# A change to a kernel

A Trainium2 kernel in Tile. Each change is traced through the code before it is run; then its result is given, and at the end why.

## The inputs

From the reference program:

~~~python
D_MODEL = 1024
BATCH = 1
SEQ = 256
DEPTH = 2
MEM_LEN = 256
HEAD_DIM = 64
SELF_WIDTH = 3 * D_MODEL // 4
N_MOBA_HEADS = SELF_WIDTH // HEAD_DIM
N_DIFF_HEADS = SELF_WIDTH // (2 * HEAD_DIM)
N_MEM_HEADS = 4
MEM_WIDTH = N_MEM_HEADS * HEAD_DIM
A_IN = 3 * SELF_WIDTH + MEM_WIDTH
B_IN = SELF_WIDTH + MEM_WIDTH
D_FF = 4 * D_MODEL
MOBA_BLOCK = 256
MOBA_TOPK = 3
Q_BLOCK = 128
MOBA_Q_CHUNK = 32
ROPE_THETA = 10000.0
EPS = 1e-6
NEG = -1e30
N_A_LAYERS = DEPTH // 2
N_B_LAYERS = DEPTH - N_A_LAYERS
N_HEADS = 16
HEAD_DIM_2 = D_MODEL // N_HEADS
D_FF_2 = ((8 * D_MODEL // 3 + 127) // 128) * 128
CONV_WIDTH = 3
CHUNK = 64
N_A_LAYERS_2 = DEPTH // 2
N_B_LAYERS_2 = DEPTH - N_A_LAYERS_2
RMS_EPS = 1e-6
FORGET_BIAS = 3.0
_drawn_inputs = setup_inputs
def setup_inputs(seed=0):
    out = dict(first_inputs(seed))
    for name, value in second_inputs(seed + 1).items():
        if name != "x":
            out[name + "_2"] = value
    return out
def setup_inputs(seed=0):
    import zlib
    import numpy as np
    out = dict(_drawn_inputs(seed))
    spreads = {}
    factors = {'a_lambda': 4.633,
     'a_subln': 2.685,
     'a_mem_norm': 8.0,
     'kv_norm': 6.894,
     'b_norm_attn': 8.0,
     'b_mem_norm': 8.0,
     'b_norm_mlp': 3.401,
     'fox_pre_g_2': 2.785}
    for name, (base, spread) in spreads.items():
        noise = np.random.default_rng([zlib.crc32(name.encode()), seed]).standard_normal(out[name].shape)
        drawn = base * np.exp(spread * noise) if base else spread * noise
        out[name] = __import__('jax').numpy.asarray(drawn.astype(out[name].dtype))
    for name, factor in factors.items():
        out[name] = (out[name] * factor).astype(out[name].dtype)
    return out
~~~

## The kernel

This version passes the check below.

~~~python
import math
from contextlib import ExitStack
import numpy as np
import concourse.bass as bass
import concourse.tile as tile
from concourse import mybir
F32 = mybir.dt.float32
F32R = mybir.dt.float32r
AF = mybir.ActivationFunctionType
ALU = mybir.AluOpType
PSUM = bass.MemoryType.PSUM
S, D, P = 256, 1024, 128
NT = S // P
KC = D // P
SELF_W = 768
F1 = 4 * D
F2 = ((8 * D // 3 + 127) // 128) * 128
H2 = 16
NEG = -1e30
EPS = 1e-6
LAM_INIT = 0.8 - 0.6 * math.exp(-0.3 * 0)
C_ID = 0
C_COS = C_ID + P
C_SIN = C_COS + 128
C_MASK = C_SIN + 128
C_STRICT = C_MASK + 256
C_TRI = C_STRICT + 256
C_ONE = C_TRI + P
C_N = C_ONE + 256
def const_table():
    c = np.zeros((P, C_N), np.float32)
    i = np.arange(P)
    c[:, C_ID:C_ID + P] = np.eye(P)
    half = 32
    inv = (1.0 / (np.float32(10000.0) ** (np.arange(half, dtype=np.float32) / half))).astype(np.float32)
    ang = np.arange(S, dtype=np.float32)[:, None] * inv[None, :]
    cos, sin = np.cos(ang).astype(np.float32), np.sin(ang).astype(np.float32)
    for t in range(NT):
        cc, ss = cos[t * P:(t + 1) * P], sin[t * P:(t + 1) * P]
        ct, st = np.concatenate([cc, cc], 1), np.concatenate([-ss, ss], 1)
        o = t * 64
        c[:, C_COS + o:C_COS + o + 64] = ct
        c[:, C_SIN + o:C_SIN + o + 64] = st
    c[:, C_MASK + P:C_MASK + 2 * P] = np.where(i[None, :] <= i[:, None], 0.0, NEG)
    c[:, C_STRICT + P:C_STRICT + 2 * P] = np.where(i[None, :] < i[:, None], 0.0, NEG)
    c[:, C_TRI:C_TRI + P] = np.where(i[:, None] <= i[None, :], 1.0, 0.0)
    c[:, C_ONE:C_ONE + 256] = 1.0
    return c
def body(ctx, tc, d, out):
    nc = tc.nc
    mm = nc.tensor.matmul
    act = nc.scalar.activation
    V = nc.vector
    cst = ctx.enter_context(tc.tile_pool(name="cst", bufs=1))
    wp = ctx.enter_context(tc.tile_pool(name="wp", bufs=1))
    ap_ = ctx.enter_context(tc.tile_pool(name="act", bufs=1))
    sm = ctx.enter_context(tc.tile_pool(name="sm", bufs=4))
    pp = ctx.enter_context(tc.tile_pool(name="pp", bufs=1, space=PSUM))
    O_BUFS = 2
    W_BUFS, RAW_BUFS, A_BUFS, T_BUFS, E_BUFS = 8, 3, 6, 3, 5
    nc.scalar.preload_act_table_set("natural_log_exp_and_others")
    def t512(name):
        return ap_.tile([P, 512], F32, name=name, tag="ev", bufs=E_BUFS)
    def a512(name, tag="at"):
        return ap_.tile([P, 512], F32, name=name, tag=tag, bufs=A_BUFS if tag == "at" else T_BUFS)
    def o256():
        return ap_.tile([P, 256], F32, name="on", tag="on", bufs=O_BUFS)
    def acc_tile(i=0):
        tag = ("acc", "pt", "po")[i]
        return pp.tile([P, 512], F32, name="acc", tag=tag, bufs=1 if i else 2)
    def tp_tile(tag="ht"):
        return pp.tile([P, 4, P], F32, name="tp", tag=tag, bufs=2 if tag == "ht" else 1)
    def sc_tile():
        return pp.tile([P, 512], F32, name="sc", tag="sc", bufs=2)
    def bc_row(ap1d, n):
        return bass.AP(tensor=ap1d.tensor, offset=ap1d.offset, ap=[[0, P], [1, n]])
    def gbc(ap1d):
        g = ap_.tile([P, D], F32, name="gb", tag="gb", bufs=1)
        with tc.issue_after(pows[3].ins):
            nc.gpsimd.dma_start(g, bc_row(ap1d, D))
        return g
    mem = ap_.tile([P, NT, D], F32, name="mem", tag="vt", bufs=1)
    x = cst.tile([P, NT, D], F32, name="x")
    con = cst.tile([P, C_N], F32, name="con")
    gr0, gr1 = t512("gr0"), t512("gr1")
    early = ["b_mem_norm", "a_norm_attn"]
    late = ["a_norm_mlp", "kv_norm", "b_norm_attn", "b_norm_mlp", "sb_pre_g_2", "kv_norm_g_2", "fox_pre_g_2",
            ("ffn_pre_g_2", 0), ("ffn_pre_g_2", 1)]
    def vec(n):
        if isinstance(n, tuple):
            return d[n[0]][n[1]]
        a = d[n]
        return a if len(a.shape) == 1 else a[0]
    def load_rows(dst, src, t):
        for c in range(2):
            cs = slice(c * 512, (c + 1) * 512)
            nc.sync.dma_start(dst[:, t, cs], src[0, t * P:(t + 1) * P, cs])
    load_rows(mem, d["mem"], 0)
    nc.scalar.dma_start(con[:, :P], d["con"][:, :P])
    nc.gpsimd.dma_start(gr0[:KC, :P], vec("a_mem_norm").rearrange("(c p) -> c p", p=P))
    ident = con[:, C_ID:C_ID + P]
    junk = cst.tile([P, 512], mybir.dt.bfloat16, name="junk")
    mhalf = cst.tile([P, 8], F32, name="mhalf")
    V.memset(mhalf, -0.5)
    gain = {}
    def to_columns(rows, n, dst):
        tp = tp_tile()
        nc.tensor.transpose(tp[:, 0, :n], rows[:n, :P], ident[:n, :n])
        V.tensor_copy(dst, tp[:, 0, :n])
    def gain_columns(rows, names, tag):
        g = cst.tile([P, len(names) * KC], F32, name=tag)
        to_columns(rows, len(names) * KC, g)
        for i, n in enumerate(names):
            gain[n] = g[:, i * KC:(i + 1) * KC]
    def load(kcs, segs):
        n = sum(s[2] for s in segs)
        r = wp.tile([P, 2048], F32, name="raw", tag="raw", bufs=RAW_BUFS)
        rv = r[:, :len(kcs) * n].rearrange("p (k n) -> p k n", n=n)
        o = 0
        for w, c0, m, _ in segs:
            wv = w.rearrange("(k p) n -> p k n", p=P)
            nc.sync.dma_start(rv[:, :, o:o + m], wv[:, kcs[0]:kcs[-1] + 1, c0:c0 + m])
            o += m
        return rv
    def split(rv, kcs, segs):
        K, n = rv.shape[1], rv.shape[2]
        per = 1 if n > 512 else 2
        res = []
        for k0 in range(0, K, per):
            k1 = min(K, k0 + per)
            hi = wp.tile([P, 1024], F32R, name="whi", tag="whi", bufs=W_BUFS)
            lo = wp.tile([P, 1024], F32R, name="wlo", tag="wlo", bufs=W_BUFS)
            hv = hi[:, :(k1 - k0) * n].rearrange("p (k n) -> p k n", n=n)
            lv = lo[:, :(k1 - k0) * n].rearrange("p (k n) -> p k n", n=n)
            if segs[0][3] is None:
                act(hv, rv[:, k0:k1], AF.Copy)
                V.tensor_tensor(lv, rv[:, k0:k1], hv.bitcast(F32), op=ALU.subtract)
            else:
                for k in range(k0, k1):
                    o = 0
                    for i, (_, _, m, g) in enumerate(segs):
                        if i + 1 < len(segs) and segs[i + 1][3] is g:
                            continue
                        e = sum(s[2] for s in segs[:i + 1])
                        gk = g[:, kcs[k]:kcs[k] + 1]
                        act(hv[:, k - k0, o:e], rv[:, k, o:e], AF.Copy, scale=gk)
                        V.scalar_tensor_tensor(lv[:, k - k0, o:e], rv[:, k, o:e], gk,
                                               hv[:, k - k0, o:e].bitcast(F32), op0=ALU.mult, op1=ALU.subtract)
                        o = e
            for k in range(k0, k1):
                res.append((hv[:, k - k0], lv[:, k - k0]))
        return res
    def weights(segs, between=None, after=()):
        pieces = [(0, 4), (4, 8)] if between is None else [(0, 2), (2, 4), (4, 8)]
        raw = []
        for a, b in pieces:
            kcs = list(range(a, b))
            raw.append((load(kcs, segs), kcs, segs))
            if between is not None and a == 0:
                between()
        with ExitStack() as order:
            for i in after:
                order.enter_context(tc.issue_after(i.ins))
            return [h for r in raw for h in split(*r)]
    def rows(w, k):
        segs = [(w, 0, D, None)]
        return split(load([k, k + 1], segs), [k, k + 1], segs)
    def mm3(acc, a, b, start, stop):
        mm(acc, lhsT=a[0], rhs=b[0], start=start, stop=False)
        mm(acc, lhsT=a[0], rhs=b[1], start=False, stop=False)
        mm(acc, lhsT=a[1], rhs=b[0], start=False, stop=stop)
    pows = []
    def power(ms, n):
        r = sm.tile([P, n], F32, name="rstd", bufs=6)
        pows.append(nc.gpsimd.tensor_tensor(r, ms, mhalf[:, :n], op=ALU.pow))
        return r
    def rstd_of(ss, n, width, scale):
        ms = sm.tile([P, n], F32, name="ms")
        q = scale ** -2
        V.tensor_scalar(ms, ss, q / width, q * EPS, op0=ALU.mult, op1=ALU.add)
        return power(ms, n)
    def row_rstd(lo, hi):
        ss = sm.tile([P, 2], F32, name="ss")
        for c, src in enumerate((lo, hi)):
            act(junk, src, AF.Square, accum_out=ss[:, c:c + 1])
        m0 = sm.tile([P, 1], F32, name="m0")
        V.tensor_scalar(m0, ss[:, 0:1], 1.0 / D, EPS, op0=ALU.mult, op1=ALU.add)
        ms = sm.tile([P, 1], F32, name="ms1")
        V.scalar_tensor_tensor(ms, ss[:, 1:2], 1.0 / D, m0, op0=ALU.mult, op1=ALU.add)
        return power(ms, 1)
    def x_rstd(t, src=None):
        src = x if src is None else src
        return row_rstd(src[:, t, :512], src[:, t, 512:])
    def yT_tiles():
        y = ap_.tile([P, KC, 2, S], F32R, name="yT", tag="yT", bufs=2)
        return y[:, :, 0], y[:, :, 1], y
    def to_T(dst, t, y, c0, g=None):
        n = y.shape[1] // P
        tp = tp_tile()
        for i in range(n):
            nc.tensor.transpose(tp[:, i, :], y[:, i * P:(i + 1) * P], ident)
        ts = slice(t * P, (t + 1) * P)
        if g is None:
            h, l = dst[0][:, c0:c0 + n, ts], dst[1][:, c0:c0 + n, ts]
            last = (act(h, tp[:, :n], AF.Copy),
                    V.tensor_tensor(l, tp[:, :n], h.bitcast(F32), op=ALU.subtract))
        else:
            for i in range(n):
                h, l = dst[0][:, c0 + i, ts], dst[1][:, c0 + i, ts]
                gk = g[:, c0 + i:c0 + i + 1]
                last = (act(h, tp[:, i], AF.Copy, scale=gk),
                        V.scalar_tensor_tensor(l, tp[:, i], gk, h.bitcast(F32), op0=ALU.mult, op1=ALU.subtract))
        return last
    def row_T(dst, t, xt, g=None, scale=None):
        for c in range(2):
            y = xt[:, c * 512:(c + 1) * 512]
            if scale is not None:
                ys = t512("y")
                V.tensor_scalar(ys, y, scale, None, op0=ALU.mult)
                y = ys
            last = to_T(dst, t, y, 4 * c, g)
        return last
    def tslice(yT, k, t):
        return (yT[0][:, k, t * P:(t + 1) * P], yT[1][:, k, t * P:(t + 1) * P])
    def mm_rows(acc, yT, t, ws):
        for k in range(KC):
            h = tslice(yT, k, t)[0]
            mm(acc, lhsT=h, rhs=ws[k][0], start=k == 0, stop=False)
            mm(acc, lhsT=h, rhs=ws[k][1], start=False, stop=False)
        for k in range(KC):
            mm(acc, lhsT=tslice(yT, k, t)[1], rhs=ws[k][0], start=False, stop=k == KC - 1)
    def proj(yT, segs, evac, ws=None):
        projs(yT, [(segs, evac)], None if ws is None else [ws])
    def projs(yT, parts, ws=None, after=()):
        if ws is None:
            ws = [weights(segs, after=after if i else ()) for i, (segs, _) in enumerate(parts)]
        for t in range(NT):
            for (segs, evac), w in zip(parts, ws):
                acc = acc_tile()[:, :sum(s[2] for s in segs)]
                mm_rows(acc, yT, t, w)
                evac(t, acc)
    def columns_T(acc, yT, ws, o):
        for k in range(KC):
            mm3(acc, tuple(h[:, o:o + P] for h in ws[k]), (yT[0][:, k, :], yT[1][:, k, :]), k == 0, k == KC - 1)
    def along_rows(rs):
        tp = tp_tile()
        for t in range(NT):
            nc.tensor.transpose(tp[:, t, :], rs[t].to_broadcast([P, P]), ident)
        R = cst.tile([P, S], F32, name="R", tag="R")
        V.tensor_copy(R, tp[:, :NT])
        return R
    def eighth(r):
        r8 = sm.tile([P, 1], F32, name="r8")
        V.tensor_scalar(r8, r, 0.125, None, op0=ALU.mult)
        return r8
    def rope(acc, t, r, dst):
        n = acc.shape[1]
        h = n // 64
        a = acc.rearrange("p (h s e) -> p h s e", s=2, e=32)
        cb, sb = C_COS + t * 64, C_SIN + t * 64
        cos = con[:, cb:cb + 64][:, None, :].to_broadcast([P, h, 64])
        t1, t2 = t512("rp1")[:, :n], t512("rp2")[:, :n]
        t2v = t2.rearrange("p (h s e) -> p h s e", s=2, e=32)
        V.scalar_tensor_tensor(t1.rearrange("p (h e) -> p h e", e=64), acc.rearrange("p (h e) -> p h e", e=64), r,
                               cos, op0=ALU.mult, op1=ALU.mult)
        for s in range(2):
            sn = con[:, sb + 32 * s:sb + 32 * s + 32][:, None, :].to_broadcast([P, h, 32])
            V.scalar_tensor_tensor(t2v[:, :, s], a[:, :, 1 - s], r, sn, op0=ALU.mult, op1=ALU.mult)
        V.tensor_tensor(dst, t1, t2, op=ALU.add)
    def heads_T(z, dst, t, p0):
        n = z.shape[1] // P
        tp = tp_tile()
        for i in range(n):
            nc.tensor.transpose(tp[:, i, :], z[:, i * P:(i + 1) * P], ident)
        act(dst[p0 // 4][:, p0 % 4:p0 % 4 + n, t * P:(t + 1) * P], tp[:, :n], AF.Copy)
    def scores(qs, ks, t, nk):
        n = len(qs[0])
        svs = [pairs(sc_tile(), nk, n) for _ in qs]
        for i in range(n):
            for sv, q, k in zip(svs, qs, ks):
                mm(sv[:, i], lhsT=q[i][:, t * P:(t + 1) * P], rhs=k[i][:, :nk], start=True, stop=True)
        return svs
    def row_scores(qT, kT, pr, t, nk, n=2):
        def heads(x):
            return [[x[pr // 4][c * 64:(c + 1) * 64, pr % 4 + j] for j in range(n)] for c in range(2)]
        return scores(heads(qT), heads(kT), t, nk)
    def pairs(tile_, nk, n=2):
        return tile_[:, :n * nk].rearrange("p (c k) -> p c k", c=n)
    def softmax_p(sv, causal, nk):
        n = sv.shape[1]
        p = pairs(a512("e"), nk, n)
        sums = sm.tile([P, n], F32, name="sums")
        nm = sm.tile([P, n], F32, name="nm")
        if causal:
            m = con[:, C_MASK + 256 - nk:C_MASK + 256]
            src = p
            for c in range(n):
                V.tensor_tensor_reduce(out=src[:, c], in0=sv[:, c], in1=m, scale=1.0, scalar=-3.0e38,
                                       op0=ALU.add, op1=ALU.max, accum_out=nm[:, c:c + 1])
        else:
            V.tensor_reduce(out=nm, in_=sv, op=ALU.max, axis=mybir.AxisListType.X)
            src = sv
        nn = sm.tile([P, n], F32, name="nn")
        V.tensor_scalar(nn, nm, -1.0, None, op0=ALU.mult)
        for c in range(n):
            act(p[:, c], src[:, c], AF.Exp, bias=nn[:, c:c + 1], accum_out=sums[:, c:c + 1])
        r = sm.tile([P, n], F32, name="rs")
        V.reciprocal(r, sums)
        return p, r
    def blocks_T(blocks):
        n = len(blocks)
        tp = tp_tile("pt")
        for i, b in enumerate(blocks):
            nc.tensor.transpose(tp[:, i, :], b, ident)
        pT = a512("pT", "pT")[:, :n * P].rearrange("p (n k) -> p n k", k=P)
        act(pT, tp[:, :n], AF.Copy)
        return pT
    def soft(sv, causal, nk):
        p, r = softmax_p(sv, causal, nk)
        for c in range(sv.shape[1]):
            V.tensor_scalar(p[:, c], p[:, c], r[:, c:c + 1], None, op0=ALU.mult)
        return p
    def weights_T(p, nk):
        return blocks_T([p[:, c, b * P:(b + 1) * P] for c in range(p.shape[1]) for b in range(nk // P)])
    def out_T(oT, t, o, c0):
        n = o.shape[1]
        h, l = (oT[i][:, c0:c0 + n, t * P:(t + 1) * P] for i in range(2))
        act(h, o, AF.Copy)
        V.tensor_tensor(l, o, h.bitcast(F32), op=ALU.subtract)
    def stick(sv, causal, nk):
        n = sv.shape[1]
        a, b = pairs(a512("ka"), nk, n), pairs(a512("kb"), nk, n)
        m = con[:, C_STRICT + 256 - nk:C_STRICT + 256][:, None, :].to_broadcast([P, n, nk])
        one = con[:, C_ONE:C_ONE + nk]
        V.tensor_tensor(a, sv, m, op=ALU.add)
        act(b, a, AF.Abs)
        act(b, b, AF.Exp, scale=-1.0)
        act(b, b, AF.Ln, bias=1.0)
        V.scalar_tensor_tensor(b, a, 0.0, b, op0=ALU.max, op1=ALU.add)
        for c in range(n):
            V.tensor_tensor_scan(out=b[:, c, ::-1], data0=one, data1=b[:, c, ::-1], initial=0.0,
                                 op0=ALU.mult, op1=ALU.add)
        V.tensor_tensor(a, a, b, op=ALU.subtract)
        act(a, a, AF.Exp)
        return a
    def quad(qT, kT, vcol, pr, t, causal, oT, c0, weigh=soft, n=2):
        nk = (t + 1) * P if causal else S
        nb = nk // P
        pTs = [weights_T(weigh(sv, causal, nk), nk) for sv in row_scores(qT, kT, pr, t, nk, n)]
        o = tp_tile("ht")
        for j in range(n):
            for b in range(nb):
                for c in range(2):
                    mm(o[c * 64:(c + 1) * 64, j], lhsT=vcol(b, 2 * (pr + j) + c), rhs=pTs[c][:, j * nb + b],
                       start=b == 0, stop=b == nb - 1)
        out_T(oT, t, o[:, :n], c0)
    def qk_tiles():
        return ([ap_.tile([P, 4, S], F32, name="qT", tag=f"q{i}", bufs=1) for i in range(2)],
                [ap_.tile([P, 4, S], F32, name="kT", tag=f"k{i}", bufs=1) for i in range(2)],
                ap_.tile([P, NT, D], F32, name="vt", tag="vt", bufs=1))
    def copy_to(dst, acc, scale):
        act(dst, acc, AF.Copy, scale=scale)
    class OutProj:
        def __init__(self, oT, w, order):
            self.oT, self.w, self.order, self.ws = oT, w, order, {}
        def run(self, t):
            a = [acc_tile(c + 1 if t else 0) for c in range(2)]
            todo = [(k, c) for k in self.order[:4] for c in range(2)] + [(k, c) for c in range(2) for k in self.order[4:]]
            for k, c in todo:
                if k not in self.ws:
                    k2 = k // 2 * 2
                    self.ws[k2], self.ws[k2 + 1] = rows(self.w, k2)
                b = tuple(h[:, c * 512:(c + 1) * 512] for h in self.ws[k])
                mm3(a[c], tslice(self.oT, k, t), b, k == self.order[0], k == self.order[-1])
            return a
    def add_residual(t, a, scale=None):
        for c in range(2):
            xs = x[:, t, c * 512:(c + 1) * 512]
            if scale is None:
                V.tensor_tensor(xs, a[c], xs, op=ALU.add)
            else:
                V.scalar_tensor_tensor(xs, a[c], scale, xs, op0=ALU.mult, op1=ALU.add)
    def add_post(t, a, g, then=None):
        r = row_rstd(a[0], a[1])
        ys = []
        for c in range(2):
            y = t512("py")
            V.tensor_tensor(y, a[c], g[:, c * 512:(c + 1) * 512], op=ALU.mult)
            ys.append(y)
        for c in range(2):
            xs = x[:, t, c * 512:(c + 1) * 512]
            V.scalar_tensor_tensor(xs, ys[c], r, xs, op0=ALU.mult, op1=ALU.add)
            if then is not None:
                then(t, c)
    n_u, last_gelu = [0], []
    def u_split(u):
        n_u[0] += 1
        hl = ap_.tile([P, 2, 512], F32R, name="u", tag=("q0", "q1", "k0", "k1")[n_u[0] % 4], bufs=1)
        hi, lo = hl[:, 0], hl[:, 1]
        act(hi, u, AF.Copy)
        V.tensor_tensor(lo, u, hi.bitcast(F32), op=ALU.subtract)
        return hi, lo
    def up_pair(yT, ws, o, j):
        s = t512("s")
        for i in range(2):
            b = sc_tile() if j == 0 else pp.tile([P, 512], F32, name="up", tag="ht", bufs=2)
            cs = slice(o + i * P, o + (i + 1) * P)
            for k in range(KC):
                mm(b, lhsT=ws[k][0][:, cs], rhs=yT[2][:, k].rearrange("p a s -> p (a s)"), start=k == 0, stop=False)
            for k in range(KC):
                mm(b[:, :S], lhsT=ws[k][1][:, cs], rhs=yT[0][:, k], start=False, stop=k == KC - 1)
            si = s[:, i * S:(i + 1) * S]
            act(si, b[:, S:], AF.Copy)
            V.tensor_tensor(si, b[:, :S], si, op=ALU.add)
        return s
    def up_tokens(yT, ws, f):
        pair = [None, None]
        for t in range(NT):
            acc = acc_tile()
            mm_rows(acc, yT, t, ws)
            ut = t512("ut")
            act(ut, acc, f)
            tp = tp_tile()
            for i in range(4):
                nc.tensor.transpose(tp[:, i, :], ut[:, i * P:(i + 1) * P], ident)
            for j in range(2):
                if t == 0:
                    pair[j] = t512("ur")
                pv = pair[j].rearrange("p (i s) -> p i s", s=S)
                act(pv[:, :, t * P:(t + 1) * P], tp[:, 2 * j:2 * j + 2], AF.Copy)
        return pair
    class Down:
        def __init__(self, w, n, finish, keep=3):
            self.w, self.n, self.finish, self.keep = w, n, finish, keep
            self.pend, self.accs = [], None
        def put(self, u, j):
            self.pend.append((u, j))
            if len(self.pend) > 1 and self.pend[0][1] < self.n - self.keep:
                self.go([self.pend.pop(0)])
        def go(self, items, last=False):
            if self.accs is None:
                self.accs = [[acc_tile(c + 1 if t else 0) for c in range(2)] for t in range(NT)]
            ws = [rows(self.w, 2 * j) for _, j in items]
            for t in range(NT):
                todo = [(u, j, wd, i, c) for (u, j), wd in zip(items, ws) for i in range(2) for c in range(2)]
                if last and t:
                    todo.sort(key=lambda e: e[4])
                for u, j, wd, i, c in todo:
                    o = i * S + t * P
                    a = (u[0][:, o:o + P], u[1][:, o:o + P])
                    b = tuple(h[:, c * 512:(c + 1) * 512] for h in wd[i])
                    mm3(self.accs[t][c], a, b, j == 0 and i == 0, j == self.n - 1 and i == 1)
                if last:
                    self.finish(t, self.accs[t])
        def end(self):
            self.go(self.pend, last=True)
    def mlp(yT, w_up, w_down, finish):
        dn = Down(w_down, F1 // 256, finish)
        for g in range(F1 // 512):
            ws = weights([(w_up, g * 512, 512, None)])
            rs = up_tokens(yT, ws, AF.Copy) if g == 0 else [None, None]
            for j in range(2):
                r = up_pair(yT, ws, j * 256, j) if rs[j] is None else rs[j]
                u = t512("u")
                V.scalar_tensor_tensor(u, r, 0.0, r, op0=ALU.max, op1=ALU.mult)
                dn.put(u_split(u), g * 2 + j)
        dn.end()
    def conv_ffn(yT, w_up, cw, cb, w_down, finish, chain):
        nch = F2 // P
        dn = Down(w_down, nch // 2, finish)
        for g in range(nch // 2):
            ws = weights([(w_up, g * 256, 256, None), (w_up, F2 + g * 256, 256, None)],
                         after=chain if g == 1 else ())
            hs = up_tokens(yT, ws, AF.Copy) if g == 0 else [None, None]
            cs = []
            for j in range(2):
                s = hs[j]
                if s is None:
                    s = up_pair(yT, ws, j * 256, j)
                h = t512("cv")
                for i in range(2):
                    ch = j * nch + 2 * g + i
                    hi, pi = h[:, i * S:(i + 1) * S], s[:, i * S:(i + 1) * S]
                    act(hi, pi, AF.Identity, scale=cw(2, ch), bias=cb(ch))
                    for tap, sh in ((1, 1), (0, 2)):
                        V.scalar_tensor_tensor(hi[:, sh:], pi[:, :S - sh], cw(tap, ch), hi[:, sh:],
                                               op0=ALU.mult, op1=ALU.add)
                cs.append(h)
            u = cs[0]
            last_gelu[:] = [act(u, u, AF.Gelu_apprx_tanh)]
            V.tensor_tensor(u, u, cs[1], op=ALU.mult)
            dn.put(u_split(u), g)
        dn.end()
    mkT, mv = {}, {}
    mT = yT_tiles()
    row_T(mT, 0, mem[:, 0])
    gain_columns(gr0, ["a_mem_norm"], "g_first")
    mr = []
    def kv_segs(l):
        return [(d[l + "_w_mem_kv"][0], 0, 512, gain[l + "_mem_norm"])]
    def mem_kv(l, ws=None):
        mkT[l] = [cst.tile([P, 2, S], F32, name="mkT" + l)]
        mv[l] = cst.tile([P, NT, 256], F32, name="mv" + l)
        def ev(t, acc):
            mk = t512("mk")
            copy_to(mk[:, :256], acc[:, :256], mr[t])
            copy_to(mv[l][:, t], acc[:, 256:], mr[t])
            heads_T(mk[:, :256], mkT[l], t, 0)
        proj(mT, kv_segs(l), ev, ws)
    def mem_attend(l, qmT, t, oT):
        quad(qmT, mkT[l], lambda b, h: mv[l][:, b, h * 64:(h + 1) * 64], 0, t, False, oT, 6)
    ws = weights(kv_segs("a"), lambda: load_rows(mem, d["mem"], 1))
    for i, n in enumerate(early):
        nc.sync.dma_start(gr1[i * KC:(i + 1) * KC, :P], vec(n).rearrange("(c p) -> c p", p=P))
    row_T(mT, 1, mem[:, 1])
    gain_columns(gr1, early, "g_early")
    mr += [x_rstd(t, mem) for t in range(NT)]
    mem_kv("a", ws)
    ws = weights(kv_segs("b"))
    for t in range(NT):
        load_rows(x, d["x"], t)
    nc.sync.dma_start(con[:, P:], d["con"][:, P:])
    xT = yT_tiles()
    for t in range(NT):
        row_T(xT, t, x[:, t], gain["a_norm_attn"])
    xr = [x_rstd(t) for t in range(NT)]
    mem_kv("b", ws)
    nch2 = 2 * F2 // P
    conv = [cst.tile([P, 4 * nch2], F32, name=f"conv{l}") for l in range(2)]
    small = ap_.tile([P, D], F32, name="small", tag="gb", bufs=1)
    gr2, lp = small[:, :P], small[:, P:P + 256]
    cr = small[:, 384:896].rearrange("p (l h e) -> p l h e", l=2, h=2)
    gsub = cst.tile([P, P], F32, name="gsub")
    with tc.issue_after(pows[-1].ins):
        nc.gpsimd.dma_start(lp, bc_row(d["a_lambda"], 256))
        nc.gpsimd.dma_start(gsub, bc_row(d["a_subln"], P))
        for i, n in enumerate(late):
            nc.gpsimd.dma_start(gr2[i * KC:(i + 1) * KC, :], vec(n).rearrange("(c p) -> c p", p=P))
        for l in range(2):
            for k in range(4):
                src = d["conv_w_2"][l, k] if k < 3 else d["conv_b_2"][l]
                nc.gpsimd.dma_start(cr[k % 2 * nch2:(k % 2 + 1) * nch2, l, k // 2],
                                    src.rearrange("(c p) -> c p", p=P))
    def tables():
        gain_columns(gr2, late, "g_late")
        for l in range(2):
            for h in range(2):
                to_columns(cr[:, l, h], 2 * nch2, conv[l][:, 2 * h * nch2:2 * (h + 1) * nch2])
    def layer_a(yT, rs):
        w = d["a_w_in"][0]
        qT, kT, v = qk_tiles()
        qmT = [cst.tile([P, 2, S], F32, name="qmT", tag="qmT")]
        oT = yT_tiles()
        r8 = [eighth(r) for r in rs]
        def turned(q):
            def f(t, acc):
                z = t512("z")
                rope(acc, t, r8[t] if q else rs[t], z)
                heads_T(z, qT if q else kT, t, 0)
            proj(yT, [(w, 0 if q else SELF_W, 512, None)], f)
        def qk_rest(t, acc):
            for q, dst, o in ((True, qT, 0), (False, kT, 256)):
                z = t512("z")[:, :256]
                rope(acc[:, o:o + 256], t, r8[t] if q else rs[t], z)
                heads_T(z, dst, t, 4)
        def v_first(t, acc):
            copy_to(v[:, t, 0:512], acc, rs[t])
        def v_qm(t, acc):
            copy_to(v[:, t, 512:768], acc[:, :256], rs[t])
            z = t512("z")[:, :256]
            V.tensor_scalar(z, acc[:, 256:], rs[t], 0.125, op0=ALU.mult, op1=ALU.mult)
            heads_T(z, qmT, t, 0)
        def diff(h, t, n=2):
            nk = (t + 1) * P
            nb = t + 1
            pr = [softmax_p(sv, True, nk) for sv in row_scores(qT, kT, h, t, nk, n)]
            nl = sm.tile([P, n], F32, name="nl")
            V.tensor_scalar(nl, pr[1][1], nlam, None, op0=ALU.mult)
            on = o256() if n == 2 else t512("on")
            wt = pr[0][0]
            for j in range(n):
                V.tensor_scalar(pr[1][0][:, j], pr[1][0][:, j], nl[:, j:j + 1], None, op0=ALU.mult)
                V.scalar_tensor_tensor(wt[:, j], pr[0][0][:, j], pr[0][1][:, j:j + 1], pr[1][0][:, j],
                                       op0=ALU.mult, op1=ALU.add)
            wT = blocks_T([wt[:, j, b * P:(b + 1) * P] for j in range(n) for b in range(nb)])
            o = tp_tile("po")
            for j in range(n):
                for b in range(nb):
                    mm(o[:, j], lhsT=wT[:, j * nb + b], rhs=v[:, b, (h + j) * P:(h + j + 1) * P],
                       start=b == 0, stop=b == nb - 1)
            ss = sm.tile([P, n], F32, name="ssd")
            for j in range(n):
                act(junk[:, :P], o[:, j], AF.Square, accum_out=ss[:, j:j + 1])
            rr = rstd_of(ss, n, P, 1.0 - LAM_INIT)
            for j in range(n):
                V.scalar_tensor_tensor(on[:, j * P:(j + 1) * P], o[:, j], rr[:, j:j + 1], gsub,
                                       op0=ALU.mult, op1=ALU.mult)
            to_T(oT, t, on, h)
        turned(False)
        turned(True)
        lpv = lp.rearrange("p (a e) -> p a e", e=64)
        lq = t512("lq")[:, :128].rearrange("p (a e) -> p a e", e=64)
        V.tensor_tensor(lq, lpv[:, 0:4:2], lpv[:, 1:4:2], op=ALU.mult)
        ls = sm.tile([P, 2], F32, name="ls")
        V.tensor_reduce(out=ls, in_=lq, op=ALU.add, axis=mybir.AxisListType.X)
        act(ls, ls, AF.Exp)
        nlam = cst.tile([P, 1], F32, name="nlam")
        V.scalar_tensor_tensor(nlam, ls[:, 1:2], -LAM_INIT, ls[:, 0:1], op0=ALU.add, op1=ALU.subtract)
        proj(yT, [(w, 2 * SELF_W, 512, None)], v_first)
        diff(0, 0, 4)
        proj(yT, [(w, 2 * SELF_W + 512, 256, None), (w, 3 * SELF_W, 256, None)], v_qm)
        diff(0, 1)
        tables()
        mem_attend("a", qmT, 0, oT)
        proj(yT, [(w, 4 * P, 256, None), (w, SELF_W + 4 * P, 256, None)], qk_rest)
        diff(2, 1)
        diff(4, 0)
        mem_attend("a", qmT, 1, oT)
        diff(4, 1)
        return OutProj(oT, d["a_w_out"][0], [0, 1, 2, 3, 6, 7, 4, 5])
    def layer_b(yT, rs, first):
        wkv, wq = d["w_kv"], d["b_w_in"][0]
        gk, gq = gain["kv_norm"], gain["b_norm_attn"]
        qT, kT, v = qk_tiles()
        qmT = [cst.tile([P, 2, S], F32, name="qmT", tag="qmT")]
        oT = yT_tiles()
        r8 = [eighth(r) for r in rs]
        def turned(q):
            def f(t, acc):
                z = t512("z")
                rope(acc, t, r8[t] if q else rs[t], z)
                heads_T(z, qT if q else kT, t, 0)
            proj(yT, [(wq, 0, 512, gq) if q else (wkv, 0, 512, gk)], f)
        def v_first(t, acc):
            copy_to(v[:, t, 0:512], acc, rs[t])
        def k_v(t, acc):
            copy_to(v[:, t, 512:768], acc[:, 256:], rs[t])
            z = t512("z")[:, :256]
            rope(acc[:, :256], t, rs[t], z)
            heads_T(z, kT, t, 4)
        def q_qm(t, acc):
            z = t512("z")
            rope(acc[:, :256], t, r8[t], z[:, :256])
            heads_T(z[:, :256], qT, t, 4)
            V.tensor_scalar(z[:, 256:], acc[:, 256:], rs[t], 0.125, op0=ALU.mult, op1=ALU.mult)
            heads_T(z[:, 256:], qmT, t, 0)
        def at(pr, t, n=2):
            quad(qT, kT, lambda b, h: v[:, b, h * 64:(h + 1) * 64], pr, t, True, oT, pr, n=n)
        turned(False)
        turned(True)
        proj(yT, [(wkv, SELF_W, 512, gk)], v_first)
        at(0, 0, 4)
        proj(yT, [(wq, 512, 256, gq), (wq, SELF_W, 256, gq)], q_qm)
        at(0, 1)
        mem_attend("b", qmT, 0, oT)
        proj(yT, [(wkv, 512, 256, gk), (wkv, SELF_W + 512, 256, gk)], k_v)
        at(2, 1)
        at(4, 0)
        mem_attend("b", qmT, 1, oT)
        at(4, 1)
        return OutProj(oT, d["b_w_out"][0], [0, 1, 2, 3, 6, 7, 4, 5])
    def layer_sb(yT, rs, first):
        w = d["sb_w_qkv_2"][0]
        qT, kT, v = qk_tiles()
        oT = yT_tiles()
        def qk(pr):
            ws = weights([(w, pr * P, 256, None), (w, D + pr * P, 256, None)])
            for i in range(2):
                acc = acc_tile()
                for j in range(2):
                    columns_T(acc[:, j * S:(j + 1) * S], yT, ws, (2 * j + i) * P)
                dst = (pr + i) // 4, (pr + i) % 4
                V.scalar_tensor_tensor(qT[dst[0]][:, dst[1]], acc[:, :S], 0.125, R, op0=ALU.mult, op1=ALU.mult)
                V.tensor_tensor(kT[dst[0]][:, dst[1]], acc[:, S:], R, op=ALU.mult)
        def vv(c):
            return ([(w, 2 * D + c * 512, 512, None)],
                    lambda t, acc: copy_to(v[:, t, c * 512:(c + 1) * 512], acc, rs[t]))
        def at(pr, t, n=2):
            quad(qT, kT, lambda b, h: v[:, b, h * 64:(h + 1) * 64], pr, t, True, oT, pr, stick, n)
        projs(yT, [vv(0), vv(1)], after=first)
        R = along_rows(rs)
        qk(0)
        qk(2)
        at(0, 0, 4)
        at(0, 1)
        qk(4)
        at(2, 1)
        qk(6)
        at(4, 0, 4)
        at(4, 1)
        at(6, 1)
        return OutProj(oT, d["sb_w_o_2"][0], list(range(KC)))
    def layer_fox(yT, rs, first):
        wkv, wq = d["w_kvf_2"], d["fox_w_q_2"][0]
        gk, gq = gain["kv_norm_g_2"], gain["fox_pre_g_2"]
        v = ap_.tile([P, NT, D], F32, name="vt", tag="vt", bufs=1)
        oT = yT_tiles()
        sums = tc.dram_tile([H2, 3, S], F32, name="sums")
        lf = cst.tile([P, NT, H2], F32, name="lf")
        bf = cst.tile([P, H2], F32, name="bf")
        with tc.issue_after(pows[3].ins):
            nc.gpsimd.dma_start(bf, bc_row(d["b_f_2"], H2))
        with tc.issue_after(last_gelu[0].ins):
            nc.scalar.preload_act_table_set("natural_log_exp_and_others")
        tri = con[:, C_TRI:C_TRI + P]
        one = con[:, C_ONE:C_ONE + P]
        lu = cst.tile([P, NT, H2], F32, name="lu")
        def v_f(t, acc):
            copy_to(v[:, t, D - 320:], acc[:, :320], rs[t])
            V.scalar_tensor_tensor(lu[:, t], acc[:, 320:], rs[t], bf, op0=ALU.mult, op1=ALU.add)
            if t == 0:
                return
            a = sm.tile([P, NT, H2], F32, name="fa", bufs=1)
            act(a, lu, AF.Abs)
            act(a, a, AF.Exp, scale=-1.0)
            act(a, a, AF.Ln, bias=1.0)
            V.scalar_tensor_tensor(lf, lu, 0.0, a, op0=ALU.min, op1=ALU.subtract)
            f = tp_tile()
            mm(f[:H2, 0], lhsT=lf[:, 0], rhs=tri, start=True, stop=True)
            mm(f[:H2, 1], lhsT=lf[:, 0], rhs=one, start=True, stop=False)
            mm(f[:H2, 1], lhsT=lf[:, 1], rhs=tri, start=False, stop=True)
            fr = ap_.tile([P, 4, S], F32, name="fr", tag="gb", bufs=1)
            act(fr[:H2, 0], f[:H2, :2], AF.Copy)
            act(fr[:H2, 2], f[:H2, :2], AF.Copy, scale=-1.0)
            V.memset(fr[:H2, 1], 1.0)
            nc.gpsimd.dma_start(sums, fr[:H2, :3])
        def vv(c0, n):
            return [(wkv, D + c0, n, gk)], lambda t, acc: copy_to(v[:, t, c0:c0 + n], acc, rs[t])
        aug = {}
        def qk(g):
            for q in (True, False):
                tag = "q" if q else "k"
                aug[g, q] = ap_.tile([P, 4, S], F32, name="aug", tag=tag + str(g % 2), bufs=1)
                row = 0 if q else 1
                nc.gpsimd.dma_start(aug[g, q][64:66], sums[g * 4:(g + 1) * 4, row:row + 2].rearrange("h r s -> r h s"))
            ws = weights([(wkv, g * 256, 256, gk), (wq, g * 256, 256, gq)])
            for i in range(2):
                acc = acc_tile()
                for j in range(2):
                    columns_T(acc[:, j * S:(j + 1) * S], yT, ws, (2 * j + i) * P)
                for c in range(2):
                    r = slice(c * 64, (c + 1) * 64)
                    V.tensor_tensor(aug[g, False][:64, 2 * i + c], acc[r, :S], R[r], op=ALU.mult)
                    V.scalar_tensor_tensor(aug[g, True][:64, 2 * i + c], acc[r, S:], 0.125, R[r],
                                           op0=ALU.mult, op1=ALU.mult)
        def at(g, t):
            nk = (t + 1) * P
            nb = t + 1
            o = tp_tile("ht")
            n = 2 if t else 4
            for h0 in range(0, 4, n):
                sv, = scores([[aug[g, True][:66, h0 + c] for c in range(n)]],
                             [[aug[g, False][:66, h0 + c] for c in range(n)]], t, nk)
                pT = weights_T(soft(sv, True, nk), nk)
                for j in range(0, n, 2):
                    for b in range(nb):
                        for c in range(2):
                            h = 4 * g + h0 + j + c
                            mm(o[c * 64:(c + 1) * 64, (h0 + j) // 2], lhsT=v[:, b, h * 64:(h + 1) * 64],
                               rhs=pT[:, (j + c) * nb + b], start=b == 0, stop=b == nb - 1)
            out_T(oT, t, o[:, :2], 2 * g)
        projs(yT, [([(wkv, 2 * D - 320, 320 + H2, gk)], v_f)])
        R = along_rows(rs)
        projs(yT, [vv(0, 384)])
        qk(0)
        qk(1)
        at(0, 0)
        at(0, 1)
        projs(yT, [vv(384, 320)])
        at(1, 0)
        qk(2)
        at(2, 0)
        at(1, 1)
        qk(3)
        at(3, 0)
        at(2, 1)
        at(3, 1)
        return OutProj(oT, d["fox_w_o_2"][0], list(range(KC)))
    def before_mlp(op, g):
        yT, r2 = yT_tiles(), []
        for t in range(NT):
            add_residual(t, op.run(t))
            row_T(yT, t, x[:, t], g)
            r = x_rstd(t)
            s = sm.tile([P, 1], F32, name="r2", bufs=4)
            V.tensor_tensor(s, r, r, op=ALU.mult)
            r2.append(s)
        return yT, r2
    def run_mlp(l, op):
        yT, r2 = before_mlp(op, gain[l + "_norm_mlp"])
        nxt = {}
        def finish(t, a):
            if t == 0:
                nxt["yT"], nxt["r"] = yT_tiles(), []
            add_residual(t, a, r2[t])
            if l == "b":
                if t == 0:
                    nxt["g"] = gbc(d["final_norm"])
                r = x_rstd(t)
                V.scalar_tensor_tensor(x[:, t], x[:, t], r, nxt["g"], op0=ALU.mult, op1=ALU.mult)
            last = row_T(nxt["yT"], t, x[:, t], gain["sb_pre_g_2"] if l == "b" else None)
            nxt.setdefault("last", last)
            nxt["r"].append(x_rstd(t))
        mlp(yT, d[l + "_w_up"][0], d[l + "_w_down"][0], finish)
        return nxt["yT"], nxt["r"], nxt["last"]
    def run_ffn(l, op, g_post):
        yT = yT_tiles()
        g = gbc(g_post)
        for t in range(NT):
            add_post(t, op.run(t), g)
            last = row_T(yT, t, x[:, t], gain["ffn_pre_g_2", l], x_rstd(t))
        g2 = gbc(d["ffn_post_g_2"][l])
        nxt = {}
        def store(t, c):
            nc.sync.dma_start(out[0, t * P:(t + 1) * P, c * 512:(c + 1) * 512], x[:, t, c * 512:(c + 1) * 512])
        def finish(t, a):
            add_post(t, a, g2, store if l else None)
            if l == 0:
                if t == 0:
                    nxt["yT"], nxt["r"] = yT_tiles(), []
                last = row_T(nxt["yT"], t, x[:, t])
                nxt.setdefault("last", last)
                nxt["r"].append(x_rstd(t))
        nn = 2 * F2 // P
        ct = conv[l]
        conv_ffn(yT, d["w_up_2"][l], lambda tap, ch: ct[:, tap * nn + ch:tap * nn + ch + 1],
                 lambda ch: ct[:, 3 * nn + ch:3 * nn + ch + 1], d["w_down_2"][l], finish, last)
        return nxt.get("yT"), nxt.get("r"), nxt.get("last")
    st = run_mlp("a", layer_a(xT, xr))
    st = run_mlp("b", layer_b(*st))
    st = run_ffn(0, layer_sb(*st), d["sb_post_g_2"][0])
    run_ffn(1, layer_fox(*st), d["fox_post_g_2"][0])
_INS = ["x", "mem", "a_norm_attn", "a_w_in", "a_lambda", "a_subln", "a_mem_norm", "a_w_mem_kv", "a_w_out",
        "a_norm_mlp", "a_w_up", "a_w_down", "kv_norm", "w_kv", "b_norm_attn", "b_w_in", "b_mem_norm",
        "b_w_mem_kv", "b_w_out", "b_norm_mlp", "b_w_up", "b_w_down", "final_norm", "sb_pre_g_2", "sb_w_qkv_2",
        "sb_w_o_2", "sb_post_g_2", "kv_norm_g_2", "w_kvf_2", "b_f_2", "fox_pre_g_2", "fox_w_q_2", "fox_w_o_2",
        "fox_post_g_2", "ffn_pre_g_2", "w_up_2", "conv_w_2", "conv_b_2", "w_down_2", "ffn_post_g_2"]
def kernel(**inputs):
    import concourse.bacc as bacc
    from concourse.bass_utils import run_bass_kernel_spmd
    nc = bacc.Bacc("TRN2", target_bir_lowering=False, num_devices=1)
    arrays, d = {}, {}
    for name in _INS:
        a = np.ascontiguousarray(inputs[name])
        arrays["in_" + name] = a
        d[name] = nc.dram_tensor("in_" + name, a.shape, mybir.dt.from_np(a.dtype), kind="ExternalInput").ap()
    con = const_table()
    arrays["in_con"] = con
    d["con"] = nc.dram_tensor("in_con", con.shape, F32, kind="ExternalInput").ap()
    out = nc.dram_tensor("out_h", (1, S, D), F32, kind="ExternalOutput").ap()
    with tile.TileContext(nc) as tc:
        with ExitStack() as ctx:
            body(ctx, tc, d, out)
    r = run_bass_kernel_spmd(nc, [arrays], core_ids=[0])
    return r.results[0]["out_h"]
~~~

## The check

Each version is built for the chip and then run in the instruction-level simulator with its race detector on. The run must end, and the outputs must be finite and agree with the reference within bounds. A version can fail by a data race, a semaphore race, a deadlock, NaN or inf, wrong values, a read of memory that it has not written, or a refusal by the build. The simulator fills memory that was never written with NaN and refuses most reads of bytes that still belong to an earlier tile. Tile gives a tile its slot at its first write; tiles of one tag take their slots in the order in which the code first writes them, while other ready work may be reordered; a deadlock over slots is found when the kernel is built. The race detector takes semaphore waits and drains, with what follows from them, as order. Queue order serves between TensorE's matmuls and transposes, except in the row-tile case below; on another engine it does not order a compute instruction's write after an earlier compute instruction's read, whatever the distance. It also counts as data races, when nothing orders them, two engines on one PSUM bank and 32-partition quadrant, reads included; two matmuls from different row tiles of one tiling mode into one bank and quadrant; and two Pool instructions in which different Q7 cores both read or both write the same 16 partitions, the cores being counted from each operand's start partition. A wait on an engine's compute instruction covers its earlier compute instructions. Most reads of SBUF or PSUM bytes last written under another tensor's name are refused, padding included.

## Change 1, to the kernel above

~~~diff
--- before.py
+++ after.py
@@ -249,6 +249,11 @@
         R = cst.tile([P, S], F32, name="R", tag="R")
         V.tensor_copy(R, tp[:, :NT])
         return R
+    def together(calls):
+        first = calls[0]()
+        with tc.issue_after(first.ins), tc.high_priority():
+            for c in calls[1:]:
+                c()
     def eighth(r):
         r8 = sm.tile([P, 1], F32, name="r8")
         V.tensor_scalar(r8, r, 0.125, None, op0=ALU.mult)
@@ -270,15 +275,14 @@
     def heads_T(z, dst, t, p0):
         n = z.shape[1] // P
         tp = tp_tile()
-        for i in range(n):
-            nc.tensor.transpose(tp[:, i, :], z[:, i * P:(i + 1) * P], ident)
+        together([lambda i=i: nc.tensor.transpose(tp[:, i, :], z[:, i * P:(i + 1) * P], ident) for i in range(n)])
         act(dst[p0 // 4][:, p0 % 4:p0 % 4 + n, t * P:(t + 1) * P], tp[:, :n], AF.Copy)
     def scores(qs, ks, t, nk):
         n = len(qs[0])
         svs = [pairs(sc_tile(), nk, n) for _ in qs]
-        for i in range(n):
-            for sv, q, k in zip(svs, qs, ks):
-                mm(sv[:, i], lhsT=q[i][:, t * P:(t + 1) * P], rhs=k[i][:, :nk], start=True, stop=True)
+        together([lambda i=i, sv=sv, q=q[i], k=k[i]: mm(sv[:, i], lhsT=q[:, t * P:(t + 1) * P], rhs=k[:, :nk],
+                                                   start=True, stop=True)
+                  for i in range(n) for sv, q, k in reversed(list(zip(svs, qs, ks)))])
         return svs
     def row_scores(qT, kT, pr, t, nk, n=2):
         def heads(x):
@@ -310,8 +314,8 @@
     def blocks_T(blocks):
         n = len(blocks)
         tp = tp_tile("pt")
-        for i, b in enumerate(blocks):
-            nc.tensor.transpose(tp[:, i, :], b, ident)
+        together([lambda i=i, b=b: nc.tensor.transpose(tp[:, i, :], b, ident)
+                  for i, b in reversed(list(enumerate(blocks)))])
         pT = a512("pT", "pT")[:, :n * P].rearrange("p (n k) -> p n k", k=P)
         act(pT, tp[:, :n], AF.Copy)
         return pT
@@ -348,11 +352,9 @@
         nb = nk // P
         pTs = [weights_T(weigh(sv, causal, nk), nk) for sv in row_scores(qT, kT, pr, t, nk, n)]
         o = tp_tile("ht")
-        for j in range(n):
-            for b in range(nb):
-                for c in range(2):
-                    mm(o[c * 64:(c + 1) * 64, j], lhsT=vcol(b, 2 * (pr + j) + c), rhs=pTs[c][:, j * nb + b],
-                       start=b == 0, stop=b == nb - 1)
+        together([lambda j=j, b=b, c=c: mm(o[c * 64:(c + 1) * 64, j], lhsT=vcol(b, 2 * (pr + j) + c),
+                                           rhs=pTs[c][:, j * nb + b], start=b == 0, stop=b == nb - 1)
+                  for j in range(n) for b in range(nb) for c in (1, 0)])
         out_T(oT, t, o[:, :n], c0)
     def qk_tiles():
         return ([ap_.tile([P, 4, S], F32, name="qT", tag=f"q{i}", bufs=1) for i in range(2)],
~~~

### Trace

1. Hunks in order.
 - New `together(calls)`: runs `calls[0]()`, then the others inside `tc.issue_after(first.ins)` and `tc.high_priority()`. It makes no tile and no semaphore of its own.
 - `heads_T`: same transposes in the same order, into one `tp` tile (tag "ht", 2 slots).
 - `scores`: same matmuls into the "sc" tiles (2 slots), with the lists for each `i` walked in reverse.
 - `blocks_T`: same transposes into "pt" (1 slot), last block first.
 - `quad`: same PV matmuls into `o` ("ht"), with `c` going 1, 0 instead of 0, 1.

2. Do the lambdas bind the right values? In `scores`, `lambda i=i, sv=sv, q=q[i], k=k[i]` evaluates its defaults as each lambda is made, so `q` inside is already head i and `q[:, t * P:(t + 1) * P]` slices its columns. For row_scores with n=2 the calls are (i0, c1), (i0, c0), (i1, c1), (i1, c0). Each `sv` still pairs with its own q and k, because the reversal acts on the zipped triples. `quad` binds j, b, c; `blocks_T` binds i and b. The free names (`tp`, `o`, `pTs`, `vcol`, `pr`, `nb`, `t`, `nk`) do not change before the calls run. The returned order of `svs` is untouched, so `softmax_p` gets c=0 first as before.

3. Are all calls made, including with short lists? blocks_T with nk=128, n=2 has 2 blocks, indices 1 then 0; nk=256, n=2 has 4, indices 3,2,1,0; nk=128, n=4 has 4. Each index is written once, and `act(pT, tp[:, :n], AF.Copy)` reads exactly those. heads_T has n=2 for 256 columns and n=4 for 512. In fox, `scores` gets one list, so the reversal does nothing: heads 0..n-1 in order. Coverage is full, and no PSUM column is left NaN.

4. `first.ins`: both `mm` and `nc.tensor.transpose` must return an object with `.ins`. The kernel already takes `.ins` from ScalarE, VectorE and Pool builders (`last`, `pows`). Each lambda returns the builder's value. The printed lines do not show the TensorE return value or the body of `tc.high_priority`; neither is guessed to fail.

5. Can the edge to `first` close a cycle? It runs from later-traced PE instructions to an earlier one. For scores, (i0, c0), (i1, c1) and (i1, c0) go behind (i0, c1). The first matmul needs q, k and an "sc" slot, and nothing from the calls behind it. For quad with t=1, n=2 the first is (j0, b0, c1), needing pTs[1]; the other seven follow. pTs[1] is made by blocks_T, traced before it, and needs nothing from `o`. All edges point back in trace order.

6. Slots of "sc". First writes are now svs[1], then svs[0]. Both are needed together and there are two slots. The next row_scores follows the readers of both (`softmax_p` or `stick`), so at most two are live in trace order. sv0's readers need "e" or "at" slots, six of them, and the transposes in "pt", none of which needs a further "sc" tile. If the second sv finds no free slot, it waits on the previous pair's readers, which do not depend on the new first matmul. The same holds where `up_pair` uses "sc": its tiles are consumed by `act(si, b[:, S:], ...)` and the add.

7. Slots of "pT" and "ht". Each quad holds two pT of three. With the last quad's two alive, the new pTs[0] takes the third and pTs[1] waits for the old PV matmuls, which were traced earlier and have their own pTs complete. Delaying `o` until pTs[1] holds an "ht" slot for less time. "pt" has one slot: the second blocks_T waits for the ACT copy of the first into its pT. With priority raised, could a later "ht" or "pt" tile overtake an earlier one? First writes of one tag stay in code order, so the overtake is barred.

8. Row tiles. In row_scores, heads c=0 lie on partitions 0-63 and c=1 on 64-127, both with K=64, hence different row tiles, for which queue order is no protection in one bank and quadrant. sv for c=0 and for c=1 are separate [P,512] fp32 tiles, 2 KiB each, one bank each, so concurrent row tiles write different banks. Within one sv, i=0 and i=1 use the same row tile. On reuse of a bank by the other row tile, the first new write waits for the old tile's release by its VectorE or ScalarE readers, and those waited on the old matmuls; later matmuls sit behind that wait. In fox every head starts at partition 0, so the row position is the same.

9. Accumulation bits in quad. The Trainium skill's PSUM page says that `first_mm` clears the bits over the bank on the quadrants the output touches. With t=1, c=1 writes partitions 64-127 (quadrants 2, 3) and c=0 writes 0-63 (quadrants 0, 1), so swapping c cannot clear the other's bits. Within c=1 the order is (j0,b0) start, (j0,b1), (j1,b0) start, (j1,b1): j0 is finished before j1 clears. Could the scheduler put (j1,b0) before (j0,b1), for instance if `v[:, 1]` arrives late? That would overwrite a partial sum. Tile gives two TensorE instructions on one bank of a tensor queue order, so the traced order holds within `o`; both calls also carry a raised priority. The same holds for (j2, ...) in the 4-pair cases, where nb=1 and each group is one matmul.

10. Reversed transposes. Each is a complete write to its own 128 columns with no accumulation; clearing bits between them leaves the data alone. The ScalarE copy depends on all of them, whichever is issued last; matmuls complete in program order, so waiting on block 0, now last, covers blocks 3..1.

11. Bank conflicts with readers: `out_T` reads `o` on ScalarE and VectorE, and both accesses are tracked as before. VectorE and ScalarE instructions are unchanged, so no new two-quadrant input and no new Pool pair arises. The raised priority is given to PE work only, and tracked dependences still gate each move. No space total changes.

12. Weighing. No certain fault was found. The riskiest new access is the first write of a fresh "sc" bank by the c=1 row tile, closed by the slot release behind that bank's readers; next is the PV order in `o`, closed by same-bank queue order. What remains is that raised priority might upset slot allocation at build time, which the printed lines do not show happening. The forecast is a pass.

Verdict before the run: it passes the check (chance of passing: 80 in 100).

### Result

The version passed the check. It also gave the right result on a Trainium2 chip.

## Why change 1 passed

A near version read memory that it had not written, or went out of bounds:

~~~text
RuntimeError: Attempt to read data for psum tensor sc_713 (id: 29) accessed memory that's uninitialized
~~~

From that version to this one:

~~~diff
--- before.py
+++ after.py
@@ -281,5 +281,5 @@
         n = len(qs[0])
         svs = [pairs(sc_tile(), nk, n) for _ in qs]
-        together([lambda sv=sv, q=q[i], k=k[i]: mm(sv[:, i], lhsT=q[:, t * P:(t + 1) * P], rhs=k[:, :nk],
+        together([lambda i=i, sv=sv, q=q[i], k=k[i]: mm(sv[:, i], lhsT=q[:, t * P:(t + 1) * P], rhs=k[:, :nk],
                                                    start=True, stop=True)
                   for i in range(n) for sv, q, k in reversed(list(zip(svs, qs, ks)))])
~~~

`together` takes a finished list, so every lambda in `scores` runs only after the comprehension has ended. A name the lambda does not freeze is looked up then, and holds its last value. The place most easily broken is therefore `mm(sv[:, i], ...)`. The line that keeps it right is `lambda i=i, sv=sv, q=q[i], k=k[i]`: each matmul writes the column block of its own head.

The near version omits `i=i`. Its `q=q[i]` and `k=k[i]` are still evaluated when each lambda is made, but `sv[:, i]` sees i = n-1 in every call. With n=2 both matmuls of a tile go to `sv[:, 1]`, and `sv[:, 0]` is never written. The message names `psum tensor sc_713` as uninitialized, which fits a read of `sv` in `softmax_p`; which one tripped is not printed.

The deciding rules are Python's late lookup of closure names, visible in the code, and the simulator's refusal of unwritten bytes, shown by the message.

The reordering itself is sound. The two c tiles of `row_scores` are separate banks. In `quad` the c halves use different quadrants, and within one c each group ends before the next `start=b == 0`, as the PSUM page requires.

The trace in hindsight. The forecast was right. Step 2 decided it: it checked how the lambdas bind, though it quoted `i=i` without saying that `sv[:, i]` depends on it; step 3 adds that all columns are covered.

Step 6 is false in a detail: `need "e" or "at" slots, six of them`. `a512("e")` passes "e" as a name; its tag is "at", the one tag with `A_BUFS` = 6. The conclusion stands.

Step 4 rested on lines not printed, the TensorE builder's return value and `tc.high_priority`; the passing build settles that both work here. It also settles the doubt in step 12 about priority upsetting slot allocation.

To carry over. When a loop becomes a list of lambdas run later, check that every loop variable used in a lambda's body, output index included, is frozen as a default; for one that is not, work out which output columns stay unwritten.
